# A change to a kernel

A Trainium2 kernel in Tile. Each change is traced through the code before it is run; then its result is given, and at the end why.

## The inputs

From the reference program:

~~~python
D_MODEL = 1024
BATCH = 1
SEQ = 512
DEPTH = 2
DEC_BATCH = 1
DEC_SEQ = 256
PAST_LEN = 128
A_GROUPS = ((128, 1), (512, 4), (2048, 16))
A_HEADS = 8
A_HEAD_DIM = 64
A_WIDTH = A_HEADS * A_HEAD_DIM
A_QKV_W = len(A_GROUPS) * A_WIDTH
B_HEADS = 4
B_DK = 128
B_DV = 256
B_KW = B_HEADS * B_DK
B_VW = B_HEADS * B_DV
B_GATE_RANK = 16
B_GATE_TAU = 16.0
B_CHUNK = 64
D_FF = 4 * D_MODEL
EPS = 1e-6
NEG = -1e30
IN_SPLITS = [A_QKV_W, A_QKV_W, A_QKV_W,
             B_KW, B_KW, B_VW, B_VW,
             B_GATE_RANK, B_GATE_RANK,
             D_MODEL, D_MODEL]
IN_COLS = int(sum(IN_SPLITS))
IN_SPLIT_POINTS = [int(c) for c in np.cumsum(IN_SPLITS)[:-1]]
kernel_name = "hybrid_dilated_gla_encoder"
_drawn_inputs = setup_inputs
def setup_inputs(seed: int = 0) -> dict:
    key = jax.random.key(seed)
    ks = jax.random.split(key, 16)
    f32 = jnp.float32
    def nrm(k, shape, scale):
        return jax.random.normal(k, shape, f32) * scale
    return {
        "x_prompt": nrm(ks[0], (BATCH, SEQ, D_MODEL), 1.0),
        "x_sample": nrm(ks[1], (DEC_BATCH, DEC_SEQ, D_MODEL), 1.0),
        "norm_mix_g": 1.0 + nrm(ks[2], (DEPTH, D_MODEL), 0.02),
        "w_in": nrm(ks[3], (DEPTH, D_MODEL, IN_COLS), D_MODEL ** -0.5),
        "gla_w_gate_fwd": nrm(ks[4], (DEPTH, B_GATE_RANK, B_KW), B_GATE_RANK ** -0.5),
        "gla_b_gate_fwd": nrm(ks[5], (DEPTH, B_KW), 0.1),
        "gla_w_gate_bwd": nrm(ks[6], (DEPTH, B_GATE_RANK, B_KW), B_GATE_RANK ** -0.5),
        "gla_b_gate_bwd": nrm(ks[7], (DEPTH, B_KW), 0.1),
        "gla_norm_g": 1.0 + nrm(ks[8], (DEPTH, B_DV), 0.02),
        "w_branch_a": nrm(ks[9], (DEPTH, A_WIDTH, D_MODEL), A_WIDTH ** -0.5),
        "w_branch_b": nrm(ks[10], (DEPTH, B_VW, D_MODEL), B_VW ** -0.5),
        "w_out": nrm(ks[11], (DEPTH, D_MODEL, D_MODEL), D_MODEL ** -0.5),
        "norm_ffn_g": 1.0 + nrm(ks[12], (DEPTH, D_MODEL), 0.02),
        "w_ff1": nrm(ks[13], (DEPTH, D_MODEL, D_FF), D_MODEL ** -0.5),
        "w_ff2": nrm(ks[14], (DEPTH, D_FF, D_MODEL), D_FF ** -0.5),
        "final_norm_g": 1.0 + nrm(ks[15], (D_MODEL,), 0.02),
    }
def setup_inputs(seed=0):
    import zlib
    import numpy as np
    out = dict(_drawn_inputs(seed))
    spreads = {}
    factors = {'norm_mix_g': 2.862,
     'gla_b_gate_fwd': 3.953,
     'gla_b_gate_bwd': 4.224,
     'gla_norm_g': 6.832,
     'final_norm_g': 8.11,
     'norm_ffn_g': 8.0}
    for name, (base, spread) in spreads.items():
        noise = np.random.default_rng([zlib.crc32(name.encode()), seed]).standard_normal(out[name].shape)
        drawn = base * np.exp(spread * noise) if base else spread * noise
        out[name] = __import__('jax').numpy.asarray(drawn.astype(out[name].dtype))
    for name, factor in factors.items():
        out[name] = (out[name] * factor).astype(out[name].dtype)
    return out
~~~

## The kernel

This version passes the check below. Parts that the changes do not touch are left out, as marked.

~~~python
from collections import deque
from contextlib import ExitStack
import numpy as np
import concourse.bass as bass
import concourse.tile as tile
from concourse import mybir
from concourse._compat import with_exitstack
F32 = mybir.dt.float32
F32R = mybir.dt.float32r
U8 = mybir.dt.uint8
AF = mybir.ActivationFunctionType
ALU = mybir.AluOpType
DM = 1024
SEQ = 512
DEC = 256
T = SEQ + DEC
DEPTH = 2
EPS = 1e-6
BIG = 1e30
NT = T // 128
NK = DM // 128
C_VA = 3072
C_QB = 4608
C_KB = 5120
C_VB = 5632
C_RB = 6656
C_GL = 7680
C_GA = 7712
C_GB = 8736
SPLITS = ((0, SEQ), (SEQ, DEC))
HT = T // 2
HALVES = ((0, HT), (HT, HT))
V_SLICES = tuple((i * 256, 256 + 32 * (i == 5)) for i in range(6))
SLOPES = np.exp2(np.float32(-8.0) * np.arange(1, 25, dtype=np.float32) / np.float32(24)).astype(np.float32)
# ... lines 35 to 37 left out
    def bias(dist, ok):
        return np.where(ok, dist, BIG).astype(f32)
    d0 = np.abs(np.arange(256)[None, :] - 64 - p[:, None])
    dp = np.abs(p[None, :] - p[:, None])
    same = (p[None, :] % 4) == (p[:, None] % 4)
    half = (p[None, :] // 64) == (p[:, None] // 64)
# ... lines 44 to 66 left out
def encoder(ctx: ExitStack, tc: tile.TileContext, a, y_prompt, y_sample):
    nc = tc.nc
    PS = bass.MemoryType.PSUM
    cst = ctx.enter_context(tc.tile_pool(name="cst", bufs=1))
    big = ctx.enter_context(tc.tile_pool(name="big", bufs=36))
    wraw = ctx.enter_context(tc.tile_pool(name="wraw", bufs=2))
    wsp = ctx.enter_context(tc.tile_pool(name="wsp", bufs=6))
    stp = ctx.enter_context(tc.tile_pool(name="stp", bufs=2))
    pac = ctx.enter_context(tc.tile_pool(name="pac", bufs=3, space=PS))
    pmx = ctx.enter_context(tc.tile_pool(name="pmx", bufs=5, space=PS))
    drm = ctx.enter_context(tc.tile_pool(name="drm", bufs=1, space=bass.MemoryType.DRAM))
    scope = {}
    def b3(name, dt=F32, shape=(128, T)):
        return big.tile(list(shape), dt, tag="b3", name=name)
    def s1(name, dt=F32, shape=(128, 256)):
        return scope["s1"].tile(list(shape), dt, tag="s1", name=name)
    def k2(name, dt, tag="k2"):
        return scope[tag].tile([128, 2, 256], dt, tag=tag, name=name)
    def st(name, shape):
        return stp.tile(list(shape), F32, tag=name, name=name)
    def pm(name, shape=(128, 512)):
        return pmx.tile(list(shape), F32, tag="pm", name=name)
    def sub(out, x, hi, eng=nc.vector):
        eng.tensor_tensor(out, x, hi.bitcast(F32), op=ALU.subtract)
    nc.scalar.preload_act_table_set("natural_log_exp_and_others")
    eye = cst.tile([128, 256], F32, name="eye")
    nc.sync.dma_start(out=eye, in_=a["mats"][:, 0:256])
    ident, ones = eye[:, 0:128], eye[:, 128:256]
    gmix = cst.tile([128, DEPTH, NK], F32, name="gmix")
    gffn = cst.tile([128, DEPTH, NK], F32, name="gffn")
    qsc = cst.tile([128, 4, 2], F32, name="qsc")
    gfin = cst.tile([128, NK], F32, name="gfin")
    nc.sync.dma_start(out=gmix[:, 0, :], in_=a["norm_mix_g"][0].rearrange("(k p) -> p k", p=128))
    def constants():
        nc.sync.dma_start(out=gmix[:, 1, :], in_=a["norm_mix_g"][1].rearrange("(k p) -> p k", p=128))
        for l in range(DEPTH):
            nc.sync.dma_start(out=gffn[:, l, :], in_=a["norm_ffn_g"][l].rearrange("(k p) -> p k", p=128))
        nc.sync.dma_start(out=qsc, in_=a["qscale"])
        nc.sync.dma_start(out=gfin, in_=a["final_norm_g"].rearrange("(k p) -> p k", p=128))
    def mixer_constants(pool):
        dist = pool.tile([128, 3, 256], F32, name="dist")
        cumT = pool.tile([128, 2, 256], F32R, name="cumT")
        mask = pool.tile([128, 256], U8, name="mask")
# ... lines 110 to 116 left out
        scope.update(dist=dist, cumT=cumT, mask=mask,
                     glT=pool.tile([98, T], F32R, name="glT"),
                     wgate=pool.tile([98, 1024], F32R, name="wgate"))
    v_dram = drm.tile([T, 24, 2, 64], F32, name="v_dram")
    s_dram = drm.tile([4, T, 4], F32, name="s_dram")
    l_dram = drm.tile([4, T, 2], F32, name="l_dram")
    x_dram = drm.tile([DM, T], F32, name="x_dram")
    ma_dram = drm.tile([2, 512, T], F32, name="ma_dram")
    la_dram = drm.tile([T, 1024], F32, name="la_dram")
    mb_dram = drm.tile([DM, T], F32, name="mb_dram")
    side = [nc.gpsimd]
    def wunit(parts, nk, nco):
        raw = wraw.tile([128, nk, nco], F32, tag="raw", name="raw")
        c = 0
        for src, n in parts:
            nc.sync.dma_start(out=raw[:, :, c:c + n], in_=src.rearrange("(k p) c -> p k c", p=128))
            c += n
        hi = wsp.tile([128, nk, nco], F32R, tag="w", name="whi")
        lo = wsp.tile([128, nk, nco], F32R, tag="w", name="wlo")
        nc.scalar.copy(hi, raw)
        sub(lo, raw, hi, side[0])
        return hi, lo
    def passes(hi, lo, xh, xl):
        return ((hi, xh), (hi, xl), (lo, xh))
    stream = deque()
    pending = deque()
    current = []
    def add(makers, body):
        entry = {"makers": list(makers), "units": [], "body": body}
        stream.append(entry)
        pending.extend((entry, m) for m in entry["makers"])
    def make_units(entry, ahead):
        while pending and (len(entry["units"]) < len(entry["makers"]) or ahead > 0):
            if len(entry["units"]) == len(entry["makers"]):
                ahead -= 1
            e, m = pending.popleft()
            e["units"].append(m())
    def prefetch():
        if stream:
            make_units(stream[0], 0)
    def dense_piece():
        while True:
            if not current:
                if not stream:
                    return None
                entry = stream.popleft()
                make_units(entry, 1)
                current.append(entry["body"](entry["units"]))
            try:
                return next(current[0])
            except StopIteration:
                current.clear()
                if not stream and later:
                    current.append(one_later())
    def run_dense():
        while dense_piece() is not None:
            pass
    def weave(steps, total):
        done = 0.0
        for i, step in enumerate(steps):
            step()
            while done < total * (i + 1) / len(steps):
                t = dense_piece()
                if t is None:
                    break
                done += t
    def mm_group(acc, n, nkt, operands, cost):
        for k in range(nkt):
            for j, (wt, xt) in enumerate(operands(k)):
                nc.tensor.matmul(acc[:, :n], wt, xt, start=(k == 0 and j == 0), stop=(k == nkt - 1 and j == 2))
            if k < nkt - 1:
                yield cost
    def feat_tile(unit, ci, x, t0, n, i, evac):
        hi, lo = unit
        acc = pac.tile([128, 512], F32, tag="acc", name="acc")
        c = slice(ci * 128, (ci + 1) * 128)
        ts = slice(t0, t0 + n)
        yield from mm_group(acc, n, len(x), lambda k: [(w[:, k, c], y[:, ts]) for w, y in passes(hi, lo, *x[k])],
                            3 * n / 2400)
        evac(i, t0, n, acc)
        yield 3 * n / 2400
    later = deque()
    def one_later():
        if later:
            yield from later.popleft()()
    def feat_dense(w, c0, x, evac, ncol=128, splits=SPLITS):
        nkt = len(x)
        per = 8 // nkt
        def maker(i, m):
            return lambda: wunit([(w[:nkt * 128, c0 + i * 128:c0 + (i + m) * 128], m * 128)], nkt, m * 128)
        def body(i):
            def f(units):
                for ci in range(per):
                    for t0, n in splits:
                        yield from feat_tile(units[0], ci, x, t0, n, i + ci, evac)
                        yield from one_later()
            return f
        for i in range(0, ncol // 128, per):
            add([maker(i, per)], body(i))
    def split2(x, hi, lo):
        nc.scalar.copy(hi, x)
        sub(lo, x, hi)
        return hi, lo
    class Quads:
        def __init__(self, n):
            self.n = n
            self.x, self.ops = [None] * n, {}
            self.b11 = None
        def first(self, p, x):
            if self.b11 is None:
                self.b11 = b3("b11h", F32R, (128, 2, HT)), b3("b11l", F32R, (128, 2, HT))
            self.x[p] = x
            self.ops["B11", p] = split2(x[:, 0:HT], *(y[:, p] for y in self.b11))
        def second(self, p, y):
            x = self.x[p]
            b11, b12, b21, b22 = x[:, 0:HT], x[:, HT:T], y[:, 0:HT], y[:, HT:T]
            t13, t24 = b3("t13"), b3("t24")
            t1, t3, t2, t4 = t13[:, 0:HT], t13[:, HT:T], t24[:, 0:HT], t24[:, HT:T]
            nc.vector.tensor_tensor(t1, b12, b11, op=ALU.subtract)
            nc.vector.tensor_tensor(t3, b22, b12, op=ALU.subtract)
            nc.vector.tensor_tensor(t2, b22, t1, op=ALU.subtract)
            nc.vector.tensor_tensor(t4, b21, t2, op=ALU.subtract)
            for z, names in ((y, ("B21", "B22")), (t13, ("T1", "T3")), (t24, ("T2", "T4"))):
                hi, lo = split2(z, b3("qh", F32R), b3("ql", F32R))
                for i, name in enumerate(names):
                    self.ops[name, p] = hi[:, i * HT:(i + 1) * HT], lo[:, i * HT:(i + 1) * HT]
    def wquad(w, m):
        raw = wraw.tile([128, 8, 128], F32, tag="raw", name="raw4")
        src = [w[:, (m + 4 * i) * 128:(m + 4 * i + 1) * 128].rearrange("(k p) c -> p k c", p=128) for i in range(2)]
        nc.sync.dma_start(out=raw[:, 0:4], in_=src[0])
        nc.sync.dma_start(out=raw[:, 4:6], in_=src[1][:, 2:4])
        nc.sync.dma_start(out=raw[:, 6:8], in_=src[1][:, 0:2])
        a11, a12, a22, a21 = (raw[:, 2 * i:2 * i + 2] for i in range(4))
        s12, s43 = (b3(n, shape=(128, 4, 128)) for n in ("s12", "s43"))
        s1, s2, s4, s3 = s12[:, 0:2], s12[:, 2:4], s43[:, 0:2], s43[:, 2:4]
        ah, al = (wsp.tile([128, 6, 128], F32R, tag="w", name=n) for n in ("ah", "al"))
        nc.vector.tensor_tensor(s1, a21, a22, op=ALU.add)
        nc.vector.tensor_tensor(s2, s1, a11, op=ALU.subtract)
        split2(raw[:, 0:6], ah, al)
        nc.vector.tensor_tensor(s4, a12, s2, op=ALU.subtract)
        nc.vector.tensor_tensor(s3, a11, a21, op=ALU.subtract)
        ops = {n: (ah[:, 2 * i:2 * i + 2], al[:, 2 * i:2 * i + 2]) for i, n in enumerate(("A11", "A12", "A22"))}
        for s, names in ((s12, ("S1", "S2")), (s43, ("S4", "S3"))):
            hi, lo = split2(s, *(scope["ws"].tile([128, 4, 128], F32R, tag="ws", name=n) for n in ("sh", "sl")))
            for i, n in enumerate(names):
                ops[n] = hi[:, 2 * i:2 * i + 2], lo[:, 2 * i:2 * i + 2]
        return ops
    def quad_dense(w, quads, add_to):
        def body(m):
            def f(units):
                banks = {}
                def product(an, bn, bank, dests):
                    def g():
                        if bank not in banks:
                            banks[bank] = pm("w" + bank), True
                        acc, new = banks[bank]
                        banks[bank] = acc, False
                        ah, al = units[0][an]
                        for p in range(quads.n):
                            bh, bl = quads.ops[bn, p]
                            for j, (x, y) in enumerate(passes(ah[:, p], al[:, p], bh, bl)):
                                nc.tensor.matmul(acc[:, :HT], x, y, start=(new and p == 0 and j == 0),
                                                 stop=(p == quads.n - 1 and j == 2), skip_group_check=True)
                        for i, k in dests:
                            add_to(m + 4 * i, k, acc[:, :HT])
                        yield quads.n * 3 * HT / 2400
                    return g
                yield from product("A11", "B11", "A", [(0, 0)])()
                yield from one_later()
                yield from product("S1", "T1", "C", [(1, 1)])()
                yield from product("A12", "B21", "B", [(0, 0)])()
                yield from one_later()
                yield from product("S2", "T2", "A", [(0, 1)])()
                yield from product("S4", "B22", "C", [(0, 1)])()
                later.append(product("S3", "T3", "A", [(1, 1)]))
                later.append(product("A22", "T4", "A", [(1, 0)]))
            return f
        for m in range(4):
            add([lambda m=m: wquad(w, m)], body(m))
    def tok_dense(parts_of, nco, x, evac, order=tuple(range(NT))):
        def f(units):
            for b in order:
                acc = pac.tile([128, 512], F32, tag="acc", name="acc")
                bs = slice(b * 128, (b + 1) * 128)
                def operands(k):
                    hi, lo = units[k // 4]
                    return [(y[:, bs], w[:, k % 4, :]) for w, y in passes(hi, lo, *x[k])]
                yield from mm_group(acc, nco, NK, operands, 3 * nco / 2400)
                evac(b, acc)
                yield 3 * nco / 2400
        add([lambda u=u: wunit(parts_of(u), 4, nco) for u in range(2)], f)
    class Norm:
        def __init__(self, g, lo=b3, tmp=b3, tokens=False, parts=SPLITS):
            self.g, self.lo, self.tmp, self.tokens, self.parts = g, lo, tmp, tokens, parts
            self.h = [None] * NK
            self.acc = {}
            self.done, self.known = set(), set()
            self.r = self.rt = self.rh = None
        def add(self, k, x, t0, n):
            if self.h[k] is None:
                self.h[k] = b3("hh", F32R), (self.lo if k < 6 else b3)("hl", F32R)
            hh, hl = (y[:, t0:t0 + n] for y in self.h[k])
            g = self.g[:, k:k + 1]
            nc.scalar.activation(hh, x, AF.Copy, scale=g)
            nc.vector.scalar_tensor_tensor(hl, x, g, hh.bitcast(F32), op0=ALU.mult, op1=ALU.subtract)
            if t0 in self.known:
                return
            if k == 0:
                self.acc[t0] = b3("nacc", shape=(128, n))
                nc.scalar.activation(self.acc[t0], x, AF.Square)
            else:
                sq = self.tmp("sq", shape=(128, n))
                nc.scalar.activation(sq, x, AF.Square)
                side[0].tensor_tensor(self.acc[t0], self.acc[t0], sq, op=ALU.add)
        def per_token(self, bs, v):
            inv_sqrt(v, self.rt[:, bs], st("tt", (128, 4))[:, 0:bs.stop - bs.start])
            nc.vector.tensor_scalar(self.rh[:, bs], self.rt[:, bs], 0.5, None, op0=ALU.mult)
        def rows(self, rows, t0, n):
            if self.rt is None:
                self.rt, self.rh = st("rt", (128, NT)), st("rh", (128, NT))
            m = n // 128
            f = st("rs", (128, 2, 4))
            for (j, half), x in rows.items():
                junk = b3("junk", shape=(128, 512))
                if j % 2:
                    nc.vector.tensor_tensor_reduce(out=junk, in0=x, in1=x, op0=ALU.mult, op1=ALU.add, scale=1.0,
                                                   scalar=0.0, accum_out=f[:, half, j:j + 1])
                else:
                    nc.scalar.activation(junk, x, AF.Square, accum_out=f[:, half, j:j + 1])
            v = st("tv", (128, 4))[:, 0:m]
            nc.vector.tensor_tensor(v, f[:, 0, 0:m], f[:, 1, 0:m], op=ALU.add)
            nc.vector.tensor_scalar(v, v, 1.0 / DM, EPS, op0=ALU.mult, op1=ALU.add)
            self.per_token(slice(t0 // 128, (t0 + n) // 128), v)
        def ready(self, t0, n):
            if t0 in self.done:
                return
            self.done.add(t0)
            if self.r is None:
                self.r = b3("nr")
            if self.tokens and self.rt is None:
                self.rt, self.rh = st("rt", (128, NT)), st("rh", (128, NT))
            if self.tokens and t0 not in self.known:
                bs = slice(t0 // 128, (t0 + n) // 128)
                sp = pm("st", (128, 4))
                for j in range(n // 128):
                    nc.tensor.matmul(sp[:, j:j + 1], self.acc[t0][:, j * 128:(j + 1) * 128], ones[:, 0:1],
                                     start=True, stop=True)
                v = st("tv", (128, 4))[:, 0:n // 128]
                nc.vector.tensor_scalar(v, sp[:, 0:n // 128], 1.0 / DM, EPS, op0=ALU.mult, op1=ALU.add)
                self.per_token(bs, v)
            ss = pm("ss")
            if t0 in self.known:
                v = b3("nv", shape=(128, n))
                for j in range(n // 128):
                    js, b = slice(j * 128, (j + 1) * 128), t0 // 128 + j
                    nc.vector.tensor_scalar(v[:, js], ident, self.rt[:, b:b + 1], None, op0=ALU.mult)
                nc.tensor.matmul(ss[:, :n], ones, v, start=True, stop=True)
                nc.scalar.copy(self.r[:, t0:t0 + n], ss[:, :n])
# ... lines 375 to 379 left out
    def inv_sqrt(v, r, t):
        nc.scalar.activation(t, v, AF.Ln)
        nc.scalar.activation(r, t, AF.Exp, scale=-0.5)
        nc.vector.tensor_tensor(t, r, r, op=ALU.mult)
        nc.vector.tensor_tensor(t, t, v, op=ALU.mult)
        nc.vector.tensor_scalar(t, t, -0.5, 1.5, op0=ALU.mult, op1=ALU.add)
        nc.vector.tensor_tensor(r, r, t, op=ALU.mult)
    def gate(out, x, r):
        nc.vector.tensor_tensor(out, x, r, op=ALU.mult)
        return nc.scalar.activation(out, out, AF.Tanh, scale=0.5)
    def split_from(drams, k, alloc_hi, alloc_lo):
        xs = [b3("spl") for _ in drams]
        for x, dram in zip(xs, drams):
            nc.sync.dma_start(out=x, in_=dram[k * 128:(k + 1) * 128, :])
        x = xs[0]
        for y in xs[1:]:
            nc.vector.tensor_tensor(x, x, y, op=ALU.add)
        hi, lo = alloc_hi("sph", F32R), alloc_lo("spl2", F32R)
        nc.scalar.copy(hi, x)
        sub(lo, x, hi)
        return hi, lo
    def attention_dense(p, w_in, nm):
        q, k = [None] * 3, [None] * 3
        for g in (1, 2, 0):
            for which, lst in ((0, q), (1, k)):
                def stacked(t0, n, acc, which=which, lst=lst):
# ... lines 406 to 414 left out
                    for hh in range(2):
# ... lines 416 to 420 left out
                        sub((lst[0][2][pb, ts] if which else hi[other, ts]), x[pb], hi[pb, ts])
                def evac(ci, t0, n, acc, g=g, which=which, lst=lst, stacked=stacked):
                    if g == 0:
                        return stacked(t0, n, acc)
                    if t0 == 0:
                        lst[g] = b3("qk")
                    o, i, r = lst[g][:, t0:t0 + n], acc[:, :n], nm.r[:, t0:t0 + n]
                    o = o.rearrange("p (r i) -> p r i", r=4)
                    i, r = (y.rearrange("p (i r) -> p r i", r=4) for y in (i, r))
                    if which == 0:
                        nc.vector.scalar_tensor_tensor(o, i, qsc[:, p, 1:2], r, op0=ALU.mult, op1=ALU.mult)
                    else:
                        nc.vector.tensor_tensor(o, i, r, op=ALU.mult)
                feat_dense(w_in, which * 1536 + g * 512 + p * 128, nm.h, evac)
        return q, k
    def attention_steps(p, q, k):
        c = p * 128
        def by_class(x, t0):
            if t0 == 0:
                return x[0:SEQ].rearrange("(i r) c -> i r c", r=4)
            return x[SEQ:T].rearrange("(i t r) c -> r i t c", t=2, r=2)
        def class_dma(tile_, x, store=False):
            pairs = [(tile_[:, 0:4, :], by_class(x, 0))]
            pairs += [(tile_[rr * 64:(rr + 1) * 64, 4:6, :], by_class(x, SEQ)[rr]) for rr in range(2)]
            for y, z in pairs:
                nc.sync.dma_start(out=z if store else y, in_=y if store else z)
        def vtile(m):
            return b3("v", F32R, (128, m, 2, 2, 64))
        def vcols(t0, n, g):
            return v_dram[t0:t0 + n, g * 8 + 2 * p:g * 8 + 2 * p + 2].rearrange("t h s c -> t (h s c)")
        def flat(x):
            return x.rearrange("p m h s c -> p m (h s c)").bitcast(F32)
# ... lines 453 to 462 left out
        lo, hi, vd = vtile(3), vtile(2), vtile(3)
# ... lines 464 to 507 left out
            def probabilities():
                for hh in range(2):
                    t = pr[hh][:, lo:hi]
                    nc.scalar.activation(t, t, AF.Exp, bias=bias[kind][:, b, hh:hh + 1], scale=-1.0)
            def transposes():
                pt = pm("pt", (128, 2, 2, 128))
                for hh in range(2):
                    for g in range(2):
                        nc.tensor.transpose(pt[0:kx[g], g, hh, :], pr[hh][:, c0[g]:c0[g] + kx[g]], ident)
                for g in range(2):
                    x = k2("ptx", F32R).rearrange("p h (s c) -> p h s c", s=2)
                    ks = slice(0, kx[g])
                    nc.scalar.copy(x[ks, :, 0], pt[ks, g])
                    sub(x[ks, :, 1], pt[ks, g], x[ks, :, 0])
                    pT.append(x)
# ... lines 523 to 547 left out
        def exchange():
            class_dma(s12, s_dram[p], store=True)
# ... lines 550 to 565 left out
        def finish():
            for hh in range(2):
                rows = slice(p * 128 + hh * 64, p * 128 + hh * 64 + 64)
                for part in range(2):
                    nc.sync.dma_start(out=ma_dram[part, rows, :], in_=mt[hh][part * 64:(part + 1) * 64])
        units = {kind: [unit(kind, b) for b in range(NT)] for kind in range(2)}
        return ([u[0] for u in units[1]] + [exchange] + [u[0] for u in units[0]] + [combine] + [lambda: None] * 4 +
                skewed([u[1] for kind in (0, 1) for u in units[kind]], 1) + [finish])
    def skewed(stages, lag):
        n = len(stages[0])
        out = []
        for i in range(len(stages) + lag * (n - 1)):
            for j in reversed(range(n)):
                if 0 <= i - lag * j < len(stages):
                    out.append(stages[i - lag * j][j])
        return out
    def gla_dense(hd, w_in, nm, gn):
        qk = {}
        vh, vl, gt = [], [], []
        def evac_qk(ci, t0, n, acc, c0):
            if t0 == 0:
                qk[c0] = b3("gqk")
            o = qk[c0][:, t0:t0 + n]
            r = nm.r[:, t0:t0 + n]
            if c0 == C_QB:
                nc.vector.scalar_tensor_tensor(o, acc[:, :n], 128.0 ** -0.5, r, op0=ALU.mult, op1=ALU.mult)
            else:
                nc.vector.tensor_tensor(o, acc[:, :n], r, op=ALU.mult)
        def evac_v(b, acc):
            i, j = divmod(b, 3)
            if j == 0:
                vh.append(b3("vh", F32R, (128, 3, 256)))
                vl.append(b3("vl", F32R, (128, 3, 256)))
            r = nm.rt[:, b:b + 1]
            nc.scalar.activation(vh[i][:, j, :], acc[:, 0:256], AF.Copy, scale=r)
            nc.vector.scalar_tensor_tensor(vl[i][:, j, :], acc[:, 0:256], r, vh[i][:, j, :].bitcast(F32),
                                           op0=ALU.mult, op1=ALU.subtract)
        def evac_r(b, acc):
            i, j = divmod(b, 3)
            if j == 0:
                gt.append(b3("gt", F32, (128, 3, 256)))
            th = s1("th")
            nc.scalar.activation(th, acc[:, 0:256], AF.Tanh, scale=nm.rh[:, b:b + 1])
            nc.vector.scalar_tensor_tensor(th, th, 1.0, acc[:, 0:256], op0=ALU.add, op1=ALU.mult)
            nc.vector.scalar_tensor_tensor(gt[i][:, j, :], th, nm.rt[:, b:b + 1], gn, op0=ALU.mult, op1=ALU.mult)
        for c0 in (C_QB, C_KB):
            feat_dense(w_in, c0 + hd * 128, nm.h, lambda ci, t0, n, acc, c0=c0: evac_qk(ci, t0, n, acc, c0))
        for c0, evac in ((C_VB, evac_v), (C_RB, evac_r)):
# ... lines 614 to 616 left out
    def gla_steps(hd, qk, vh, vl, gt):
# ... lines 618 to 623 left out
        def vv(b):
            i, j = divmod(b, 3)
            return vh[i][:, j, :], vl[i][:, j, :]
        def pair(b):
            qv = qt[:, b * 128:(b + 2) * 128].rearrange("p (j c) -> p j c", j=2)
            kv = kt[:, b * 128:(b + 2) * 128].rearrange("p (j c) -> p j c", j=2)
            la, ap, eqk, kds = [], [], [], []
            def load():
                lraw = k2("lraw", F32, "lr")
                nc.sync.dma_start(out=lraw, in_=la_dram[b * 128:(b + 2) * 128, hd * 256:(hd + 1) * 256]
                                  .rearrange("(j p) c -> p j c", p=128))
                lh, ll = k2("lh", F32R), k2("ll", F32R)
                nc.scalar.copy(lh, lraw)
                sub(ll, lraw, lh)
                la.extend((lh, ll))
# ... lines 639 to 665 left out
            def k_tokens():
                for d, (kd, js, sj) in enumerate(kds):
                    tp = pm("kp", (128, 2, 128))
                    for j in js:
                        nc.tensor.transpose(tp[:, j, :], kd[:, j, :], ident)
                    kh, kl = s1("kdh", F32R, (128, 2, 128)), s1("kdl", F32R, (128, 2, 128))
                    nc.scalar.copy(kh[:, sj], tp[:, sj])
                    sub(kl[:, sj], tp[:, sj], kh[:, sj])
                    for j in js:
                        kdh[d, b + j], kdl[d, b + j] = kh[:, j, :], kl[:, j, :]
# ... lines 676 to 691 left out
            def f():
                up = pm("up", (128, 256))
                for i, (x, y) in enumerate(passes(kdh[d, b], kdl[d, b], *vv(b))):
                    nc.tensor.matmul(up, x, y, start=(i == 0), stop=(i == 2))
                sn = s1("sn")
                prev = sums.pop((d, b), None)
                if prev is None:
                    nc.vector.tensor_copy(sn, up)
                else:
                    nc.vector.scalar_tensor_tensor(sn, prev, dec[:, d, b:b + 1], up, op0=ALU.mult, op1=ALU.add)
                sums[d, nxt] = sn
                sh, sl = s1("sh", F32R), s1("sl", F32R)
                nc.scalar.copy(sh, sn)
                sub(sl, sn, sh)
                state[d, nxt] = sh, sl
            return f
        def output(b):
            def f():
                op = pm("go", (128, 256))
                mm = list(passes(*att.pop(b), *vv(b)))
                for d in range(2):
                    if (d, b) in state:
                        mm += passes(*qi.pop((d, b)), *state.pop((d, b)))
                for i, (x, y) in enumerate(mm):
                    nc.tensor.matmul(op, x, y, start=(i == 0), stop=(i == len(mm) - 1))
                o = s1("o")
                nc.vector.tensor_copy(o, op)
                sq = s1("osq")
                nc.scalar.activation(sq, o, AF.Square, accum_out=ssum[:, b:b + 1])
                os[b] = o
            return f
        rs = []
        def scale():
            r, t = st("grs", (128, NT)), st("grt", (128, NT))
            nc.vector.tensor_scalar(ssum, ssum, 1.0 / 256, EPS, op0=ALU.mult, op1=ALU.add)
            inv_sqrt(ssum, r, t)
            rs.append(r)
        def gated(b):
            def f():
                for bb in (b, b + 1):
                    i, j = divmod(bb, 3)
                    o = os[bb]
                    nc.vector.scalar_tensor_tensor(o, o, rs[0][:, bb:bb + 1], gt[i][:, j, :], op0=ALU.mult, op1=ALU.mult)
            return f
        def finish(b):
            def f():
                tp = pm("tp", (128, 2, 2, 128))
                for j in range(2):
                    for f in range(2):
                        nc.tensor.transpose(tp[:, f, j, :], os[b + j][:, f * 128:(f + 1) * 128], ident)
                for f in range(2):
                    dst = mt[f][:, b * 128:(b + 2) * 128]
                    src = tp[:, f].rearrange("p j c -> p (j c)")
                    nc.scalar.copy(dst, src) if f else nc.vector.tensor_copy(dst, src)
            return f
        def store():
            for f in range(2):
                nc.sync.dma_start(out=mb_dram[(2 * hd + f) * 128:(2 * hd + f + 1) * 128, :], in_=mt[f])
        (l4, a4, b4, t4, k4), (l2, a2, b2, t2, k2_), (l0, a0, b0, t0, k0) = (pair(b) for b in (4, 2, 0))
# ... lines 751 to 755 left out
    class Last:
        def __init__(self, xT):
            self.xT = xT
            self.acc, self.y = {}, {}
            self.left = [2 * len(HALVES) for _ in range(4)]
        def add(self, k, x, t0, n):
            if t0 not in self.acc:
                self.acc[t0] = b3("lacc", shape=(128, n))
                nc.scalar.activation(self.acc[t0], x, AF.Square)
            else:
                sq = b3("lsq", shape=(128, n))
                nc.scalar.activation(sq, x, AF.Square)
                nc.vector.tensor_tensor(self.acc[t0], self.acc[t0], sq, op=ALU.add)
            nc.scalar.activation(x, x, AF.Copy, scale=gfin[:, k:k + 1])
            m = k % 4
            self.left[m] -= 1
            if self.left[m] == 0:
                self.to_tokens(m)
# ... lines 774 to 796 left out
        def rms(self):
            sp = pm("st", (128, NT))
            for b in range(NT):
                t0 = b * 128 // HT * HT
                nc.tensor.matmul(sp[:, b:b + 1], self.acc[t0][:, b * 128 - t0:(b + 1) * 128 - t0], ones[:, 0:1],
                                 start=True, stop=True)
            v, r, t = st("fv", (128, NT)), st("fr", (128, NT)), st("ft", (128, NT))
            nc.vector.tensor_scalar(v, sp, 1.0 / DM, EPS, op0=ALU.mult, op1=ALU.add)
            inv_sqrt(v, r, t)
            return r
    xT = [b3("xT") for _ in range(NK)]
    def load_x(src, t0, n, nm):
        rows = {}
        for half in range(2):
            for j in range(n // 128):
                t = rows[j, half] = start.tile([128, 512], F32, tag="xin", name="xin")
# ... lines 813 to 821 left out
    def spill(k):
        nc.sync.dma_start(out=x_dram[k * 128:(k + 1) * 128, :], in_=xT[k])
    norm = Norm(gmix[:, 0, :], tokens=True)
    first = ExitStack()
    start = first.enter_context(tc.tile_pool(name="start", bufs=12))
    load_x(a["x_sample"].rearrange("o s d -> (o s) d"), SEQ, DEC, norm)()
    for l in range(DEPTH):
# ... lines 829 to 832 left out
        for c0, nco in V_SLICES[4:] + V_SLICES[3::-1] if l == 0 else V_SLICES[::-1]:
            nv = min(nco, 1536 - c0)
            def parts(u, c0=c0, nco=nco, nv=nv):
                rows = slice(u * 512, (u + 1) * 512)
                out = [(w_in[rows, C_VA + c0:C_VA + c0 + nv], nv)]
                return out + ([(w_in[rows, C_GL:C_GL + 32], 32)] if nv < nco else [])
            def evac(b, acc, c0=c0, nco=nco, nv=nv):
                for t0, n in nm.parts:
                    if t0 <= b * 128 < t0 + n:
                        nm.ready(t0, n)
                t = b3("vst", F32R, (128, 4, 2, 64))
                r = nm.rt[:, b:b + 1]
                v = acc[:, 0:256].rearrange("p (h c) -> p h c", h=4)
                nc.scalar.activation(t[:, :, 0], v, AF.Copy, scale=r)
                nc.vector.scalar_tensor_tensor(t[:, :, 1], v, r, t[:, :, 0].bitcast(F32),
                                               op0=ALU.mult, op1=ALU.subtract)
                nc.sync.dma_start(out=v_dram[b * 128:(b + 1) * 128, c0 // 64:c0 // 64 + 4], in_=t.bitcast(F32))
                if nv == nco:
                    return
                gl = s1("gl", shape=(128, 32))
                nc.vector.tensor_scalar(gl, acc[:, nv:nco], r, None, op0=ALU.mult)
                gx = s1("gx", F32R, (128, 128))
                nc.scalar.copy(gx[:, 0:32], gl)
                sub(gx[:, 32:64], gl, gx[:, 0:32])
                nc.vector.tensor_copy(gx[:, 64:96], gx[:, 0:32].bitcast(F32))
                nc.vector.tensor_copy(gx[:, 96:98], ones[:, 0:2])
                gxs[b] = gx
# ... lines 860 to 872 left out
        mixer_constants(mixers.enter_context(tc.tile_pool(name=f"mxc{l}", bufs=1)))
        scope["s1"] = mixers.enter_context(tc.tile_pool(name=f"sml{l}", bufs=30))
        scope["k2"] = mixers.enter_context(tc.tile_pool(name=f"smk{l}", bufs=6))
        scope["lr"] = mixers.enter_context(tc.tile_pool(name=f"slr{l}", bufs=2))
        for _ in range((10 if l == 0 else 6) * NK):
            dense_piece()
        raw = wraw.tile([98, 4, 256], F32, tag="raw", name="graw")
# ... lines 880 to 891 left out
        def gate_transpose(b):
            tp = pm("tp")
            nc.tensor.transpose(tp[0:98, 0:128], gxs[b][:, 0:98].bitcast(F32), ident)
            nc.vector.tensor_copy(glT[:, b * 128:(b + 1) * 128], tp[0:98, 0:128])
        def decay_start(b, i):
            z = pm("z")
            nc.tensor.matmul(z, glT[:, b * 128:(b + 1) * 128], wgate[:, i * 512:(i + 1) * 512], start=True, stop=True)
            e = k2("le", F32).rearrange("p a c -> p (a c)")
            nc.scalar.activation(e, z, AF.Abs)
            nc.scalar.activation(e, e, AF.Exp, scale=-1.0)
            zs[b, i] = z, e
        def decay_end(b, i):
            z, e = zs.pop((b, i))
            nc.scalar.activation(e, e, AF.Ln, bias=1.0)
            nc.vector.scalar_tensor_tensor(e, z, 0.0, e, op0=ALU.min, op1=ALU.subtract)
            nc.sync.dma_start(out=la_dram[b * 128:(b + 1) * 128, i * 512:(i + 1) * 512], in_=e)
# ... lines 908 to 912 left out
        gn = cst.tile([128, 256], F32, tag="gn", name="gn")
# ... lines 914 to 925 left out
        ta = []
        for hd in range(4):
# ... lines 928 to 930 left out
            else:
                for k in range(NK):
                    def evac(ci, t0, n, acc, k=k):
                        if t0 == 0:
                            ta.append(b3("sga"))
                        gate(ta[k][:, t0:t0 + n], acc[:, :n], nm.r[:, t0:t0 + n])
# ... lines 937 to 941 left out
        ffp = ffn.enter_context(tc.tile_pool(name=f"ffp{l}", bufs=15))
        scope["ws"] = ffn.enter_context(tc.tile_pool(name=f"wsq{l}", bufs=7))
        def f3(name, dt=F32, shape=(128, T)):
            return ffp.tile(list(shape), dt, tag="f3", name=name)
        sgb = []
        def gate_b(k):
            def evac(ci, t0, n, acc):
                if t0 == 0:
                    sgb.append(f3("sgb"))
                ins = gate(sgb[k][:, t0:t0 + n], acc[:, :n], nm.r[:, t0:t0 + n])
                if k == NK - 1 and t0:
                    with tc.issue_after(ins.ins if hasattr(ins, "ins") else ins):
                        nc.scalar.preload_act_table_set("natural_log_exp_and_others")
            feat_dense(w_in, C_GB + k * 128, h, evac)
        xa = [split_from((ma_dram[0], ma_dram[1]), k, f3, f3) for k in range(4)]
        for k in range(4):
            gate_b(k)
        def evac(k, t0, n, acc):
            s = ta[k][:, t0:t0 + n]
            nc.vector.scalar_tensor_tensor(s, s, 1.0, acc[:, :n], op0=ALU.add, op1=ALU.mult)
        feat_dense(a["w_branch_a"][l], 0, xa, evac, ncol=DM)
        run_dense()
        xb = [split_from((mb_dram,), k, f3 if k < 7 else b3, b3) for k in range(NK)]
        for k in range(4, NK):
            gate_b(k)
        mg = []
        def evac(k, t0, n, acc):
            s = sgb[k][:, t0:t0 + n]
            nc.vector.scalar_tensor_tensor(s, s, 1.0, acc[:, :n], op0=ALU.add, op1=ALU.mult)
            nc.vector.tensor_tensor(s, s, ta[k][:, t0:t0 + n], op=ALU.add)
            if len(mg) <= k:
                mg.append((b3("mgh", F32R), b3("mgl", F32R)))
            mh, ml = mg[k]
            nc.scalar.copy(mh[:, t0:t0 + n], s)
            sub(ml[:, t0:t0 + n], s, mh[:, t0:t0 + n])
        feat_dense(a["w_branch_b"][l], 0, xb, evac, ncol=DM)
        run_dense()
        xT = []
        for k in range(NK):
            t = f3("xT")
            nc.sync.dma_start(out=t, in_=x_dram[k * 128:(k + 1) * 128, :])
            xT.append(t)
        fnorm = Norm(gffn[:, l, :], lo=f3)
        def evac(k, t0, n, acc, xT=xT, fnorm=fnorm):
            x = xT[k][:, t0:t0 + n]
            nc.vector.scalar_tensor_tensor(x, acc[:, :n], 0.5, x, op0=ALU.mult, op1=ALU.add)
            fnorm.add(k, x, t0, n)
        feat_dense(a["w_out"][l], 0, mg, evac, ncol=DM, splits=HALVES)
        run_dense()
        last = l == DEPTH - 1
        norm = None if last else Norm(gmix[:, l + 1, :], tmp=f3, tokens=True, parts=HALVES)
        out = Last(xT) if last else None
        chunks = [Quads(2) for _ in range(8)]
        def up(t, fnorm=fnorm):
            c, i = divmod(t, 4)
            q = []
            def evac(ci, t0, n, acc):
                if t0 == 0:
                    q.append(b3("hq"))
                fnorm.ready(t0, n)
                r = f3("rl", shape=(128, n))
                nc.vector.scalar_tensor_tensor(r, acc[:, :n], 0.0, fnorm.r[:, t0:t0 + n], op0=ALU.max, op1=ALU.mult)
                nc.scalar.activation(q[0][:, t0:t0 + n], r, AF.Square)
                if i < 2 and t0 == 0:
                    chunks[c].first(i, q[0])
                elif i >= 2 and t0:
                    chunks[c].second(i - 2, q[0])
            feat_dense(a["w_ff1"][l], t * 128, fnorm.h, evac, splits=HALVES)
        def down(c, xT=xT, norm=norm):
            left = {}
            def add_to(k, half, acc):
                t0 = half * HT
                x = xT[k][:, t0:t0 + HT]
                nc.vector.tensor_tensor(x, x, acc, op=ALU.add)
                left[k, half] = left.get((k, half), 1 if k >= 4 and half == 0 else 2) - 1
                if c < 7 or left[k, half]:
                    return
                if last:
                    out.add(k, x, t0, HT)
                    return
                norm.add(k, x, t0, HT)
                if left.get((k, 1 - half), 1) == 0:
                    spill(k)
# ... lines 1025 to 1034 left out
_INS = ["x_prompt", "x_sample", "norm_mix_g", "w_in", "gla_w_gate_fwd", "gla_b_gate_fwd", "gla_w_gate_bwd",
        "gla_b_gate_bwd", "gla_norm_g", "w_branch_a", "w_branch_b", "w_out", "norm_ffn_g", "w_ff1", "w_ff2",
        "final_norm_g"]
def kernel(**inputs):
# ... lines 1039 to 1044 left out
    for name, v in given.items():
        arrays[f"in_{name}"] = v
        args[name] = nc.dram_tensor(f"in_{name}", v.shape, mybir.dt.from_np(v.dtype), kind="ExternalInput").ap()
    y_prompt = nc.dram_tensor("y_prompt", (1, SEQ, DM), F32, kind="ExternalOutput").ap()
    y_sample = nc.dram_tensor("y_sample", (1, DEC, DM), F32, kind="ExternalOutput").ap()
# ... lines 1050 to 1054 left out
~~~

## The check

Each version is built for the chip and then run in the instruction-level simulator with its race detector on. The run must end, and the outputs must be finite and agree with the reference within bounds. A version can fail by a data race, a semaphore race, a deadlock, NaN or inf, wrong values, a read of memory that it has not written, or a refusal by the build. The simulator fills memory that was never written with NaN and refuses most reads of bytes that still belong to an earlier tile. Tile gives a tile its slot at its first write; tiles of one tag take their slots in the order in which the code first writes them, while other ready work may be reordered; a deadlock over slots is found when the kernel is built. The race detector takes semaphore waits and drains, with what follows from them, as order. Queue order serves between TensorE's matmuls and transposes, except in the row-tile case below; on another engine it does not order a compute instruction's write after an earlier compute instruction's read, whatever the distance. It also counts as data races, when nothing orders them, two engines on one PSUM bank and 32-partition quadrant, reads included; two matmuls from different row tiles of one tiling mode into one bank and quadrant; and two Pool instructions in which different Q7 cores both read or both write the same 16 partitions, the cores being counted from each operand's start partition. A wait on an engine's compute instruction covers its earlier compute instructions. Most reads of SBUF or PSUM bytes last written under another tensor's name are refused, padding included.

## Change 1, to the kernel above

~~~diff
--- before.py
+++ after.py
@@ -141,14 +141,14 @@
     stream = deque()
     pending = deque()
     current = []
-    def add(makers, body):
-        entry = {"makers": list(makers), "units": [], "body": body}
+    def add(makers, body, cost=8.0):
+        entry = {"makers": list(makers), "units": [], "body": body, "cost": cost}
         stream.append(entry)
         pending.extend((entry, m) for m in entry["makers"])
     def make_units(entry, ahead):
         while pending and (len(entry["units"]) < len(entry["makers"]) or ahead > 0):
             if len(entry["units"]) == len(entry["makers"]):
-                ahead -= 1
+                ahead -= pending[0][0]["cost"]
             e, m = pending.popleft()
             e["units"].append(m())
     def prefetch():
@@ -160,7 +160,7 @@
                 if not stream:
                     return None
                 entry = stream.popleft()
-                make_units(entry, 1)
+                make_units(entry, 7.0)
                 current.append(entry["body"](entry["units"]))
             try:
                 return next(current[0])
@@ -221,25 +221,28 @@
         def __init__(self, n):
             self.n = n
             self.x, self.ops = [None] * n, {}
-            self.b11 = None
+            self.b11 = {}
         def first(self, p, x):
-            if self.b11 is None:
-                self.b11 = b3("b11h", F32R, (128, 2, HT)), b3("b11l", F32R, (128, 2, HT))
+            if p // 2 not in self.b11:
+                self.b11[p // 2] = b3("b11h", F32R, (128, 2, HT)), b3("b11l", F32R, (128, 2, HT))
             self.x[p] = x
-            self.ops["B11", p] = split2(x[:, 0:HT], *(y[:, p] for y in self.b11))
-        def second(self, p, y):
+            self.ops["B11", p] = split2(x[:, 0:HT], *(y[:, p % 2] for y in self.b11[p // 2]))
+        def second(self, p, y, pools=(b3, b3, b3)):
             x = self.x[p]
             b11, b12, b21, b22 = x[:, 0:HT], x[:, HT:T], y[:, 0:HT], y[:, HT:T]
             t13, t24 = b3("t13"), b3("t24")
             t1, t3, t2, t4 = t13[:, 0:HT], t13[:, HT:T], t24[:, 0:HT], t24[:, HT:T]
+            def split(z, names, pool):
+                hi, lo = split2(z, pool("qh", F32R), pool("ql", F32R))
+                for i, name in enumerate(names):
+                    self.ops[name, p] = hi[:, i * HT:(i + 1) * HT], lo[:, i * HT:(i + 1) * HT]
             nc.vector.tensor_tensor(t1, b12, b11, op=ALU.subtract)
             nc.vector.tensor_tensor(t3, b22, b12, op=ALU.subtract)
+            split(y, ("B21", "B22"), pools[0])
             nc.vector.tensor_tensor(t2, b22, t1, op=ALU.subtract)
             nc.vector.tensor_tensor(t4, b21, t2, op=ALU.subtract)
-            for z, names in ((y, ("B21", "B22")), (t13, ("T1", "T3")), (t24, ("T2", "T4"))):
-                hi, lo = split2(z, b3("qh", F32R), b3("ql", F32R))
-                for i, name in enumerate(names):
-                    self.ops[name, p] = hi[:, i * HT:(i + 1) * HT], lo[:, i * HT:(i + 1) * HT]
+            split(t13, ("T1", "T3"), pools[1])
+            split(t24, ("T2", "T4"), pools[2])
     def wquad(w, m):
         raw = wraw.tile([128, 8, 128], F32, tag="raw", name="raw4")
         src = [w[:, (m + 4 * i) * 128:(m + 4 * i + 1) * 128].rearrange("(k p) c -> p k c", p=128) for i in range(2)]
@@ -292,7 +295,72 @@
                 later.append(product("A22", "T4", "A", [(1, 0)]))
             return f
         for m in range(4):
-            add([lambda m=m: wquad(w, m)], body(m))
+            add([lambda m=m: wquad(w, m)], body(m), cost=quads.n * 21 * HT / 2400)
+    def long_dense(w, quads, add_to):
+        raws, banks = {}, {}
+        def load(m):
+            if m % 2:
+                z = [scope["ws"].tile([128, 4, 128], F32, tag="ws", name="wr") for _ in range(4)]
+            else:
+                y = [wraw.tile([128, 8, 128], F32, tag="raw", name="raw8") for _ in range(2)]
+                z = [y[i // 2][:, i % 2 * 4:i % 2 * 4 + 4] for i in range(4)]
+            for i, j in ((0, 0), (1, 0), (1, 1), (0, 1)):
+                c = (m + 4 * i) * 128
+                nc.sync.dma_start(out=z[2 * i + j], in_=w[j * 512:(j + 1) * 512, c:c + 128]
+                                  .rearrange("(k p) c -> p k c", p=128))
+            raws[m] = dict(zip(("A11", "A12", "A21", "A22"), z))
+        def maker(m, an):
+            def f():
+                if m == 0 and an == "A11":
+                    load(0)
+                if m < 3 and an == "A12":
+                    load(m + 1)
+                r = raws[m]
+                if an == "S1":
+                    r["S3"] = scope["ws"].tile([128, 4, 128], F32, tag="ws", name="s3")
+                    nc.vector.tensor_tensor(r["S3"], r["A11"], r["A21"], op=ALU.subtract)
+                    nc.vector.tensor_tensor(r["A21"], r["A21"], r["A22"], op=ALU.add)
+                    r["S1"] = r["A21"]
+                elif an == "S2":
+                    nc.vector.tensor_tensor(r["A11"], r["S1"], r["A11"], op=ALU.subtract)
+                    r["S2"] = r["A11"]
+                elif an == "S4":
+                    nc.vector.tensor_tensor(r["A12"], r["A12"], r["S2"], op=ALU.subtract)
+                    r["S4"] = r["A12"]
+                op = wsp.tile([128, 8, 128], F32R, tag="w", name="aop")
+                return split2(r[an], op[:, 0:4], op[:, 4:8])
+            return f
+        def product(m, bn, bank, dests):
+            def f(units):
+                if (bank, m) not in banks:
+                    banks[bank, m] = pm("w" + bank), True
+                acc, new = banks[bank, m]
+                banks[bank, m] = acc, False
+                (ah, al), = units
+                n = quads.n
+                for p in range(n):
+                    bh, bl = quads.ops[bn, p]
+                    for j, (x, y) in enumerate(passes(ah[:, p], al[:, p], bh, bl)):
+                        nc.tensor.matmul(acc[:, :HT], x, y, start=(new and p == 0 and j == 0),
+                                         stop=(p == n - 1 and j == 2), skip_group_check=True)
+                    if p < n - 1:
+                        yield 3 * HT / 2400
+                for i, k in dests:
+                    add_to(m + 4 * i, k, acc[:, :HT])
+                yield 3 * HT / 2400
+            return f
+        p1, p5, p2 = ("A11", "B11", "A", [(0, 0)]), ("S1", "T1", "C", [(1, 1)]), ("A12", "B21", "B", [(0, 0)])
+        p6, p3 = ("S2", "T2", "A", [(0, 1)]), ("S4", "B22", "C", [(0, 1)])
+        p7, p4 = ("S3", "T3", "A", [(1, 1)]), ("A22", "T4", "A", [(1, 0)])
+        order = []
+        for m in range(4):
+            own = [(m, p) for p in ((p1, p2, p5, p6, p3) if m == 0 else (p1, p5, p2, p6, p3))]
+            if m:
+                own.insert(1, (m - 1, p7))
+                own.insert(4, (m - 1, p4))
+            order += own
+        for m, (an, bn, bank, dests) in order + [(3, p7), (3, p4)]:
+            add([maker(m, an)], product(m, bn, bank, dests), cost=quads.n * 3 * HT / 2400)
     def tok_dense(parts_of, nco, x, evac, order=tuple(range(NT))):
         def f(units):
             for b in order:
@@ -964,29 +1032,39 @@
         xb = [split_from((mb_dram,), k, f3 if k < 7 else b3, b3) for k in range(NK)]
         for k in range(4, NK):
             gate_b(k)
-        mg = []
-        def evac(k, t0, n, acc):
-            s = sgb[k][:, t0:t0 + n]
-            nc.vector.scalar_tensor_tensor(s, s, 1.0, acc[:, :n], op0=ALU.add, op1=ALU.mult)
-            nc.vector.tensor_tensor(s, s, ta[k][:, t0:t0 + n], op=ALU.add)
-            if len(mg) <= k:
-                mg.append((b3("mgh", F32R), b3("mgl", F32R)))
-            mh, ml = mg[k]
-            nc.scalar.copy(mh[:, t0:t0 + n], s)
-            sub(ml[:, t0:t0 + n], s, mh[:, t0:t0 + n])
-        feat_dense(a["w_branch_b"][l], 0, xb, evac, ncol=DM)
+        merged = Quads(4)
+        xT = [None] * NK
+        def load_xT(k):
+            xT[k] = f3("xT")
+            nc.sync.dma_start(out=xT[k], in_=x_dram[k * 128:(k + 1) * 128, :])
+        def branch_b(k):
+            def evac(ci, t0, n, acc):
+                s = sgb[k][:, t0:t0 + n]
+                nc.vector.scalar_tensor_tensor(s, s, 1.0, acc[:, :n], op0=ALU.add, op1=ALU.mult)
+                nc.vector.tensor_tensor(s, s, ta[k][:, t0:t0 + n], op=ALU.add)
+                if k < 4 and t0 == 0:
+                    merged.first(k, sgb[k])
+                elif k >= 4 and t0:
+                    if k == 7:
+                        load_xT(0)
+                        load_xT(4)
+                    merged.second(k - 4, sgb[k], (f3, f3, b3) if k == 7 else (b3, b3, b3))
+            feat_dense(a["w_branch_b"][l], k * 128, xb, evac)
+        for k in (0, 4, 1, 5, 2, 6, 3, 7):
+            branch_b(k)
         run_dense()
-        xT = []
-        for k in range(NK):
-            t = f3("xT")
-            nc.sync.dma_start(out=t, in_=x_dram[k * 128:(k + 1) * 128, :])
-            xT.append(t)
-        fnorm = Norm(gffn[:, l, :], lo=f3)
-        def evac(k, t0, n, acc, xT=xT, fnorm=fnorm):
-            x = xT[k][:, t0:t0 + n]
-            nc.vector.scalar_tensor_tensor(x, acc[:, :n], 0.5, x, op0=ALU.mult, op1=ALU.add)
-            fnorm.add(k, x, t0, n)
-        feat_dense(a["w_out"][l], 0, mg, evac, ncol=DM, splits=HALVES)
+        for k in (1, 5, 2, 6, 3, 7):
+            load_xT(k)
+        fnorm = Norm(gffn[:, l, :], tmp=f3, parts=HALVES)
+        parts = {}
+        def evac(k, half, acc, xT=xT, fnorm=fnorm, parts=parts):
+            t0 = half * HT
+            x = xT[k][:, t0:t0 + HT]
+            nc.vector.scalar_tensor_tensor(x, acc, 0.5, x, op0=ALU.mult, op1=ALU.add)
+            parts[k, half] = parts.get((k, half), 1 if k >= 4 and half == 0 else 2) - 1
+            if parts[k, half] == 0:
+                fnorm.add(k, x, t0, HT)
+        long_dense(a["w_out"][l], merged, evac)
         run_dense()
         last = l == DEPTH - 1
         norm = None if last else Norm(gmix[:, l + 1, :], tmp=f3, tokens=True, parts=HALVES)
~~~

### Trace

1. Hunks in order.
- `add`/`make_units`/`dense_piece`: lookahead becomes a cost budget of 7.0; changes how many weight units (tags "raw", "w", "ws", and "b3" for `s12`/`s43`) are built ahead.
- `Quads`: `b11` becomes a dict per pair of p; `second` takes pools and reorders the splits (tags "b3", "f3").
- `quad_dense`: cost `quads.n * 21 * HT / 2400`.
- `long_dense` (new): raw tiles in "raw" (even m) or "ws" (odd m), S1, S2 and S4 in place, S3 in "ws", `op` in "w", accumulators in "pm".
- Layer body: `mg` is removed, `merged = Quads(4)`, `branch_b` order 0,4,1,5,2,6,3,7, `load_xT` moved, `fnorm` with `tmp=f3`, new `evac`.

2. Lookahead. With the default cost 8.0, ahead goes 7 to -1: one unit, as before. `quad_dense` costs 2·21·384/2400 = 6.72, so ahead goes 7, 0.28, -6.44: two makers ahead if pending holds them. `long_dense` costs 1.92, so ahead goes 7, 5.08, 3.16, 1.24, -0.68: four ahead. Each pop adds four more whether or not its own unit is already made, so production outruns consumption.

3. Does `feat_dense` with `SPLITS` feed `merged.first` early? `first` runs at `t0 == 0` (n=512) and reads `x[:, 0:HT]` = 0:384, already final. `second(k-4)` runs at t0=512 of k≥4 and reads all of `sgb[k-4]` and `sgb[k]`. Both are finished, since k-4 precedes k in the order. `per` = 8//8 = 1 and ci is ignored. `b11[p // 2][:, p % 2]` covers p 0..3. Closed.

4. Algebra and in-place updates. The order list is:
e0 (0,A11), e1 (0,A12), e2 (0,S1), e3 (0,S2), e4 (0,S4), e5 (1,A11), e6 (0,S3), e7 (1,S1), e8 (1,A12), e9 (0,A22), e10 (1,S2), e11 (1,S4), e12 (2,A11), e13 (1,S3), e14 (2,S1), e15 (2,A12), e16 (1,A22), and so on, 28 entries.
`z[2*i+j]` gives A11=(0,0), A12=(0,1), A21=(1,0), A22=(1,1), matching `wquad`. S3 is taken before A21 is overwritten; A11 is split before S2 overwrites it, and A12 before S4. Bank A accumulates P1, P6, P7, P4; C accumulates P5, P3. C11=P1+P2, C12=(P1+P6)+(P5+P3), C22=P5+(P1+P6+P7), C21=P1+P6+P7+P4, where T4=b21-t2 carries the sign. The counts in `parts` (1 for k≥4 half 0, else 2) agree. Values are consistent.

5. Program order of makers against bodies in `long_dense`. The stream holds only these 28 entries, after `run_dense()`.
- Pop e0: maker 0, then makers 1–4; body 0.
- Pop e1: makers 5–8; body 1.
- Pop e2: makers 9–12; body 2.
- Pop e3: makers 13–16. Pop e4: 17–20. Pop e5: 21–24. Pop e6: 25–27.
Each maker writes one `op` in tag "w", `bufs=6`, through `nc.scalar.copy` and a DVE `sub`. An `op` is released only after its body's matmuls.

6. Does tag "w" close a cycle? op0–op5 take the six slots; op6 needs body 0's matmuls, op n needs body n-6's matmuls. First writes keep that order. Body n's matmuls need op n and, for a new bank, a "pm" slot. The "pm" slot is freed by `evac` on DVE. If engine queues kept strict program order, DVE would hold maker 12's `sub` (needs body 6) ahead of body 2's `evac`. Other ready work may be reordered, however, so the `evac` can pass a blocked maker. Tag "w" alone therefore leaves no cycle; the other tags written from makers and evacs decide.

7. Tag "ws", `bufs=7`. First-write order: maker 1 `load(1)`: four `wr`; maker 2: s3(0), five live; maker 7: s3(1), six live; maker 14: s3(2), seventh or a freed one. s3(0) is freed by maker 6's split. Maker 15 `load(3)`: four more `wr`. Live then are wr(1) A21/S1 (last read by maker 10, S2), A11/S2 (maker 11), A12/S4 (maker 11), A22 (maker 16), s3(1) (maker 13), s3(2) (maker 20). By maker 15 only A22(1) and s3(2) remain, so 2+4 = 6 ≤ 7. Maker 21's s3(3) fits too. No slot waits on a later writer.

8. Tag "raw", `bufs=2`. `load(0)` takes both: y0 = A11, A12; y1 = A21, A22. `load(2)` sits in maker 8 (1,A12). The DMA order is (0,0), (1,0), so the new y0 is written first and then the new y1. Old y0 is freed after maker 4 (S4). Old y1 is freed only after maker 9 (0,A22) reads A22. Maker 9 comes later in code, but needs only op9 in "w", which needs body 3; none of that needs `load(2)`. Op8's split reads `raws[1]`, not the new tiles. The DMA can wait on the sync queue while maker 9 proceeds on ScalarE and VectorE. On the sync queue the `load_xT` DMAs precede it in code. This is a backward dependency that should resolve without reordering, since nothing that maker 9 needs is behind the DMA on the sync queue; it holds with one unit ahead as well.

9. Tag "pm", `bufs=5`. First writes: A0 (e0), B0 (e1), C0 (e2), A1 (e5), C1 (e7), B1 (e8). B0 frees after its evac, C0 after e4, A0 after e9. At e8 the live banks are A0, A1, C1, B1: four. Each evac needs `xT[k]` and, on the last part, `fnorm.add`. Each tile is padded to a bank, and Tile orders the mid-group DVE read against the next accumulate. Closed subject to step 10.

10. Tags "f3" (15) and "b3" (36). At the end of `branch_b`: "f3" holds xb hi ×7 until k=7's last matmul, which precedes that evac, so they are free. `sgb[3]`, `sgb[7]` are live, then xT0, xT4 and four splits: 8, falling to 6. Six more xT make 12, plus `sq` temps and later `rl`: within 15. Earlier peak: xb 7 + sgb 8 = 15, as in the passing code.
"b3" during `branch_b`: ta 8, xb lo 8 + hi 1 = 17. Add b11 4 and three `second` calls at 6 each = 18, while ta k is freed as consumed. At `second(2)` (k=6): ta 3, 7 live (2), xb 9, b11 4, 12 earlier, 6 new, t13/t24 2 = 35, plus `gn`-free leftovers; `h` was freed after `gate_b(7)`. It fits 36. At k=7: xb and ta are free, 4+18+2+2 = 26.
During `long_dense`: 24 quads live until the last products. `fnorm.h` now takes hi and lo from "b3": 16, plus 2 `nacc` = 42 at full count. Timing: m=0 adds k0 (2+nacc), k4; m=1, m=2 likewise: 12+2+24 = 38 by the end of m=2, but (2,p7) runs after (3,p1). k6's first `add` comes at (2,p7) [k6 half 1, second part]; before it 24+2+10 = 36. After (3,p1), b11's 4 tiles are free: 32, +2 = 34. k3 at (3,p2): +2 = 36 at most; k7 at (3,p7) follows (3,p3), which frees B21/B22 tiles. The `sq` temps moved to "f3". The count touches 36 exactly and never exceeds it.

11. `Norm.add` requires k==0 first per half. Half 0: k0 at e1 precedes k4 at e9. Half 1: k0 at e4 precedes k4 at e6. `acc` is written before it is read.

12. FFN lookahead. Lines after `down` are left out. A unit ahead of 6.72 allows two makers: `wquad` holds 4 "ws" tiles (7 slots) and 2 "w" tiles. Three in code before a body need 12 "ws"; later ones wait on earlier bodies' matmuls. `s12`/`s43` take "b3" slots in code order and stay held while "ws" is full. With runaway lookahead all four quads plus `up` units are written before body 1. Blocked s12/s43 hold "b3" slots only briefly in chain; `later` products keep ws(m) live until body m+1, which needs 8 "ws" in the passing code too, with S1/S2 freed early.

13. Weighing. Values and first reads hold. Slot counts fit exactly, which points to a layout made for the budget. The remaining risk is the runaway lookahead of step 5: makers written up to 20 entries early combine tag orders. In the FFN, "w" first-write order then puts later `up` units and `wquad` units ahead, while "b3" `s12` of far-ahead quads precede `hq` and `qh` tiles of earlier bodies; those s tiles cannot be freed until "ws" frees, which needs bodies waiting on later "b3" writes once the 36 slots fill. That cycle is likely but depends on unseen interleaving. Forecast: a slot deadlock at build.

Verdict before the run: it deadlocks (chance of passing: 40 in 100).

### Result

The version deadlocked.

~~~text
DeadlockException: Deadlock detected!
Tile sl_12075 (needed by I-12077, InstTensorTensor from kernel.py::90) is waiting for a slot of tag 'ws' of pool 'wsq0' (bufs=7); all of that tag's slots are held by sh_12048, sh_12052, sh_12070, sh_12074, sl_12049, sl_12053, sl_12071.
Tile ah_12165 (needed by I-12169, InstTensorCopy from kernel.py::217) is waiting for a slot of tag 'w' of pool 'wsp' (bufs=6); all of that tag's slots are held by ah_12040, ah_12062, ah_12143, al_12041, al_12063, al_12144.
Tile raw_12323 (needed by I-12324, InstDMACopy from kernel.py::132) is waiting for a slot of tag 'raw' (without tag= or offset=, a tile's tag is its name) of pool 'wraw' (bufs=2); all of that tag's slots are held by raw4_12159, raw_12256.
Tile ql_12253 (needed by I-12255, InstTensorTensor from kernel.py::90) is waiting for a slot of tag 'b3' of pool 'big' (bufs=36); all of that tag's slots are held by b11h_11651, b11l_11652, hh_10736, hh_10890, hh_10925, hh_11008, hh_11043, hh_11126, hh_11161, hh_11230, hl_10737, hl_10891, hl_10926, hl_11009, hl_11044, hl_11127, hl_11162, hl_11231, nr_11293, qh_12013, qh_12019, qh_12023, qh_12242, qh_12248, qh_12252, ql_12014, ql_12020, ql_12024, ql_12243, ql_12249, s12_12141, s12_12163, s43_12061, s43_12142, s43_12164, t24_12239.
If the tiles on a line above must be live at the same time, raise bufs= for their tag or give some of them another tag.
  line 1128, in kernel: with tile.TileContext(nc) as tc:
~~~

## Trying a fix

Step 13 names this cycle: `ql_12253` wants "b3", where `s12_12141`, `s12_12163`, `s43_12061`, `s43_12142` and `s43_12164` sit behind "ws". The price of 6.72 in `quad_dense` buys two `wquad` units per pop against 7.0. The repair must restore one there, because `long_dense` needs the budget.

~~~diff
--- before.py
+++ after.py
@@ -296,5 +296,5 @@
             return f
         for m in range(4):
-            add([lambda m=m: wquad(w, m)], body(m), cost=quads.n * 21 * HT / 2400)
+            add([lambda m=m: wquad(w, m)], body(m))
     def long_dense(w, quads, add_to):
         raws, banks = {}, {}
~~~

At cost 8.0 the budget of 7.0 buys one unit per pop, so a surplus no longer grows in the FFN. New tightness comes from `fnorm`: sixteen h tiles and `nr`, fourteen chunk tiles, a next `hq` with two b11 tiles, and `s12` with `s43` make 36 of 36. Products need no further "b3" slot, so waits should resolve. The left-out order of `up` and `down`, and a fault hidden in layer 1, are the remaining risks. Chance of passing: 82 in 100.

The patched version passed the check.

The run confirms that default cost 8.0 in `quad_dense` removes the deadlock; it was not run on a chip. The patch cures it and gives up the second unit ahead there. "The repair must restore one there" is too strong: lowering "b3" demand through `fnorm` is another place, unrun, and that `long_dense` "needs the budget" is untested. "Products need no further "b3" slot" fails at `c` 7, where `add_to` reaches `norm.add`. "36 of 36" guesses the left-out order.

## Why change 1 failed

Rule (message): a tile waits while all slots of its tag are held. Before the change, `make_units(entry, 1)` made one unit ahead per pop in the feed-forward, and `lo=f3` kept six `hl` tiles out of "b3", so 11 norm tiles lay there instead of 17. After the change a pop can make two `wquad` units ahead. At the deadlock three `s43` and two `s12` tiles hold "b3" slots, and `s43_12061` waits for the "ws" tile `sl_12075`. The "ws" tiles of the first quad are freed only by its products, and product `S2` with `T2` needs the last split of `t24_12239`, whose low half `ql_12253` waits for "b3". That the quads and this split belong to one chunk is read from the tile numbers, since the order of `up` and `down` is left out. The run shows that restoring the first protection is enough, with the 17 left in place.

On a chip. The build stops while the instructions are being ordered, so no program exists and nothing reaches a chip.

The trace in hindsight. The forecast of the trace was right. Step 13 decided it, naming the "b3"–"ws" cycle as a guess resting on unseen interleaving; the message confirms it.

Step 12 is false in "hold "b3" slots only briefly": five `s12`/`s43` are held at the deadlock. Step 13's "up to 20 entries early" is false: maker 27 is made at pop e6, 21 early.

Step 10 counted 16 `fnorm.h` tiles in "b3" but never carried them into the feed-forward, where they hold 16 of its 36 slots. The `long_dense` lookahead of step 5, ranked as part of the risk in step 13, is unchanged in the patched version, which settles the doubts of steps 6 and 8.

To carry over. When a change deepens a prefetch or moves long-lived tiles to another tag, recount that tag in every later phase where those tiles stay live, including the temporaries of prefetched units that are freed only after an earlier body runs.
